# A change to a kernel

A Trainium2 kernel in raw Bass. Each change is traced through the code before it is run; then its result is given, and at the end why.

## The inputs

From the reference program:

~~~python
D_MODEL = 1024
BATCH = 1
SEQ = 512
DEPTH = 1
DEC_BATCH = 1
DEC_SEQ = 64
PAST_LEN = 512
CHUNK = 64
SSM_WIDTH = D_MODEL
SSM_GROUP = 16
SSM_GROUPS = SSM_WIDTH // SSM_GROUP
SSM_STATE = 64
N_HEADS = 16
HEAD_DIM = 64
N_KV_HEADS = 4
Q_PER_KV = N_HEADS // N_KV_HEADS
ATT_WIDTH = N_HEADS * HEAD_DIM
KV_WIDTH = N_KV_HEADS * HEAD_DIM
WINDOW = 128
WIN_CHUNKS = WINDOW // CHUNK
N_MEM = 256
X_HEADS = 4
X_HEAD_DIM = D_MODEL // X_HEADS
X_WIDTH = X_HEADS * X_HEAD_DIM
D_FF = 4 * D_MODEL
EPS = 1e-6
NEG_INF = -1e30
OFF_Q = SSM_WIDTH
OFF_K = OFF_Q + ATT_WIDTH
OFF_V = OFF_K + KV_WIDTH
OFF_GS = OFF_V + KV_WIDTH
OFF_GA = OFF_GS + D_MODEL
IN_WIDTH = OFF_GA + D_MODEL
kernel_name = "hybrid_s5_swa_streaming_step"
~~~

The reference program's inputs, by name, type and shape:

~~~text
x_prompt: float32 [1, 512, 1024]
x_sample: float32 [1, 64, 1024]
mem_prompt: float32 [1, 256, 1024]
cache_win_k: float32 [1, 1, 128, 4, 64]
cache_win_v: float32 [1, 1, 128, 4, 64]
state_ssm_re: float32 [1, 1, 64, 64]
state_ssm_im: float32 [1, 1, 64, 64]
cache_mem_k: float32 [1, 1, 256, 4, 256]
cache_mem_v: float32 [1, 1, 256, 4, 256]
norm_mix_pre: float32 [1, 1024]
norm_mix_post: float32 [1, 1024]
w_in: float32 [1, 1024, 4608]
ssm_a_re: float32 [1, 64, 64]
ssm_a_im: float32 [1, 64, 64]
ssm_log_dt: float32 [1, 64]
ssm_b_re: float32 [1, 64, 64, 16]
ssm_b_im: float32 [1, 64, 64, 16]
ssm_c_re: float32 [1, 64, 16, 64]
ssm_c_im: float32 [1, 64, 16, 64]
ssm_d: float32 [1, 1024]
w_glu: float32 [1, 1024, 1024]
attn_sinks: float32 [1, 16]
p_ssm: float32 [1, 1024, 1024]
p_att: float32 [1, 1024, 1024]
w_out: float32 [1, 1024, 1024]
norm_x_pre: float32 [1, 1024]
norm_x_post: float32 [1, 1024]
norm_mem: float32 [1, 1024]
w_xq: float32 [1, 1024, 1024]
w_xk: float32 [1, 1024, 1024]
w_xv: float32 [1, 1024, 1024]
w_xo: float32 [1, 1024, 1024]
norm_ff_pre: float32 [1, 1024]
norm_ff_post: float32 [1, 1024]
w_ff1: float32 [1, 1024, 4096]
w_ff2: float32 [1, 4096, 1024]
~~~

## The kernel

This version passes the check below. Parts that the changes do not touch are left out, as marked.

~~~python
import math
from contextlib import ExitStack
import concourse.bass as bass
from concourse import mybir
F32 = mybir.dt.float32
F32R = mybir.dt.float32r
I32 = mybir.dt.int32
ACT = mybir.ActivationFunctionType
ALU = mybir.AluOpType
AX = mybir.AxisListType
P = 128
D = 1024
KT = D // P
TP, TS = 512, 64
TT = TP + TS
HT = TT // 2
EPS = 1e-6
NMEM = 256
# ... lines 19 to 25 left out
PB = 4
# ... lines 27 to 31 left out
T_Z, T_PATT, T_GLU, T_PSSM, T_WOUT = 0, 36, 44, 52, 60
T_XK, T_XV, T_XQ, T_XO, T_FF = 68, 76, 84, 92, 100
QUARTERS = 4
T_END = T_FF + 16 * QUARTERS
AHEAD = 3
SSM_SLABS = {m: list(range(12 + 3 * m, 15 + 3 * m)) for m in range(8)}
G_MIX_PRE, G_MIX_POST, G_X_PRE, G_X_POST, G_MEM, G_FF_PRE, G_FF_POST, G_D = range(8)
# ... lines 39 to 42 left out
        self.eng, self.sem, self.base, self.k, self.i, self.per = eng, sem, 0, 0, None, 0
# ... lines 44 to 54 left out
def build(nc, a):
    ds = bass.ds
    ctx = ExitStack()
    with ctx:
        def at(off, name, shape, dt=F32):
            with ExitStack() as s:
                if off:
                    s.enter_context(nc.sbuf_tensor(f"below_{name}", [P, off // 4], F32))
                return s.enter_context(nc.sbuf_tensor(name, shape, dt))
        X0 = 5120
        A0 = X0 + KT * TT * 4
        W0 = A0 + 2 * KT * TT * 4
        N0 = W0 + 10 * KT * P * 4
        Z0 = N0 + 5 * TT * 4
        S0 = Z0 + 20 * TT * 4
        ident = at(0, "ident", [P, P])
        ones = at(512, "ones", [P, P])
        gains = at(1024, "gains", [P, 64])
        eps = at(1280, "eps", [P, 1])
# ... lines 74 to 85 left out
        memss = at(3840, "memss", [P, 8])
        mxw = at(3872, "mxw", [P, 8])
        xss = at(3904, "xss", [P, 3, 8])
# ... lines 89 to 95 stand in the diff
        wraw = [at(W0 + s * 4096, f"wraw{s}", [P, KT, P]) for s in range(2)]
        wH = [at(W0 + (2 + s) * 4096, f"wH{s}", [P, KT, P], F32R) for s in range(4)]
        wL = [at(W0 + (6 + s) * 4096, f"wL{s}", [P, KT, P], F32R) for s in range(4)]
        sq = at(N0, "sq", [P, 2, TT])
        raw = at(N0 + 2 * TT * 4, "raw", [P, 2, TT])
        acc = at(N0 + 4 * TT * 4, "acc", [P, TT])
        z = at(Z0, "z", [P, 20, TT])
        Q0 = Z0 + 8 * TT * 4
        q4 = at(Q0, "q4", [P, 4, TT // CH, 2 * CH])
        K0 = Z0 + 16 * TT * 4
# ... lines 106 to 112 left out
        def nxt(name, shape, dt=F32):
# ... lines 114 to 152 left out
        bias = nxt("bias", [P, 8, 192])
# ... lines 154 to 167 left out
        bH = at(S0, "bH", [P, KT, TT], F32R)
        bL = at(S0 + KT * TT * 4, "bL", [P, KT, TT], F32R)
# ... lines 170 to 174 left out
        memr = at(S0 + 46080, "memr", [P, D])
        rs = at(S0 + 50176, "rs", [P, TT])
        memn = at(N0 + 2 * TT * 4, "memn", [P, D])
        mk = at(S0, "mk", [P, 2, D])
        mv = at(S0 + 8192, "mv", [P, 2, D])
# ... lines 180 to 197 stand in the diff
        sp_ = ctx.enter_context(nc.psum_tensor("sp", [P, 4, 512], F32))
        x_copy = nc.dram_tensor("x_scratch", (P, KT * TT), F32).ap()
        gates = nc.dram_tensor("gates_scratch", (16, P, TT), F32).ap()
# ... lines 201 to 207 left out
        def sem(name):
            return ctx.enter_context(nc.semaphore(name))
# ... lines 210 to 218 left out
        w_loaded = [sem(f"w_loaded{s}") for s in range(2)]
# ... lines 220 to 225 left out
        smv_loaded = sem("smv_loaded")
        stored = sem("stored")
        state_stored = sem("state_stored")
        mem_stored = sem("mem_stored")
        wh_done = sem("wh_done")
        wl_done = sem("wl_done")
        gemm_done = sem("gemm_done")
        evac_act = sem("evac_act")
        evac_dve = sem("evac_dve")
        in_h = sem("in_h")
        in_l = sem("in_l")
# ... lines 237 to 256 left out
        rs_ready = sem("rs_ready")
# ... lines 258 to 314 left out
        xpt_cp = sem("xpt_cp")
        xo_ps = sem("xo_ps")
        ca_h = sem("ca_h")
# ... lines 318 to 323 stand in the diff
        yh_ready = sem("yh_ready")
        xtok_ps = sem("xtok_ps")
        xtok_cp = sem("xtok_cp")
        unit_ps = sem("unit_ps")
        ff2_evac = sem("ff2_evac")
# ... lines 329 to 336 left out
        w_of = {n: a[n][0].rearrange("(k p) c -> p k c", p=P)
                for n in ("w_in", "p_att", "w_glu", "p_ssm", "w_out", "w_xk", "w_xv", "w_xq", "w_xo", "w_ff1")}
        w_ff2 = a["w_ff2"][0].rearrange("(k p) c -> p k c", p=P)
        tok = [(i * P, min(P, TT - i * P)) for i in range(5)]
# ... lines 341 to 358 stand in the diff
        XD = {1: 0, 3: 8, 5: 16}
        SUM_BANK = {1: 0, 2: 0, 3: 2, 4: 2, 5: 2}
# ... lines 361 to 363 left out
        def _(sp):
            def load_w(t, s, src):
                if not isinstance(t, int) or t >= 2:
                    sp.wait_ge(wl_done, t - 1)
                sp.dma_start(wraw[s][:], src).then_inc(w_loaded[s], 16)
            for i, (t0, n) in enumerate(tok):
                src = a["x_prompt"][0, t0:t0 + n, :] if i < 4 else a["x_sample"][0]
                sp.dma_start(xin[0:n, i, :], src).then_inc(x_loaded[i], 16)
# ... lines 372 to 376 left out
            for i, name in enumerate(("ssm_a_re", "ssm_a_im", None, "state_ssm_re", "state_ssm_im")):
                if name:
                    src = a[name][0] if len(a[name].shape) == 3 else a[name][0, 0]
# ... lines 380 to 393 left out
            with sp.Fori(5, 18) as i:
                for j in range(2):
                    load_w(2 * i + j, j, w_of["w_in"][:, :, ds(256 * i + j * P, P)])
# ... lines 397 to 403 stand in the diff
                            for s in range(2):
                                sp.wait_ge(gate_stored[s], 16 * 8)
# ... lines 406 to 415 left out
                    if (t0 == T_PSSM and j >= 6) or (t0 == T_WOUT and j < 2):
                        n = (6 + j if t0 == T_PSSM else 14 + j)
                        sp.wait_ge(gsig_ready, n - 1)
                        sp.dma_start(gate[:, n % 2], gates[n - 8]).then_inc(gate_loaded[n % 2], 16)
                    if t0 == T_WOUT and j in (0, 3):
                        i = j // 3
# ... lines 422 to 433 stand in the diff
                    load_w(T_FF + 16 * q + j, j % 2, w_of["w_ff1"][:, :, 1024 * q + j * P:1024 * q + (j + 1) * P])
                for j in range(8):
                    c, i = j // 4, j % 4
                    t = T_FF + 8 + 16 * q + j
                    sp.wait_ge(wl_done, t - 1)
                    sp.dma_start(wraw[j % 2][:].rearrange("p (k a) c -> p k (a c)", k=2),
                                 w_ff2[:, 8 * q + 2 * i:8 * q + 2 * i + 2, 512 * c:512 * c + 512]).then_inc(w_loaded[j % 2], 16)
            for u in range(4):
                if u == 3:
                    sp.wait_ge(yh_ready, 1)
                    sp.dma_start(a["y_sample"][0], oh[0:TS].rearrange("p c x -> p (c x)")).then_inc(stored, 16)
                sp.wait_ge(y_ready, u + 1)
                sp.dma_start(a["y_prompt"][0][u * P:(u + 1) * P, :], oT[:, u, :]).then_inc(stored, 16)
# ... lines 447 to 450 left out
        def _(pool):
# ... lines 452 to 547 left out
            def add_square(n, k):
                pool.wait_ge(sq_ready, SQUARES[n] + k + 1)
                g.tensor_tensor(acc[:], acc[:], sq[:, k % 2], ALU.add).then_inc(sq_used, 1)
                pool.wait_ge(sq_used, ADDS[n] + k)
            def add_x(first, k):
                pool.wait_ge(x_part, first + k + 1)
                g.tensor_tensor(x[:, k, :], x[:, k, :], raw[:, k % 2, :], ALU.add).then_inc(x_done, 1)
            for k in range(1, KT):
                add_square(1, k)
            pool.wait_ge(x_back, 16)
            for k in range(KT):
                add_x(0, k)
# ... lines 560 to 569 stand in the diff
                else:
                    pool.wait_ge(ff2_evac, 37 + u)
                g.tensor_tensor(o_tile(u, c), o_tile(u, 0) if c == 0 else s_tile(u), gff[:, 512 * c:512 * c + 512], ALU.mult) \
                 .then_inc(gained, 1)
            pool.wait_ge(gff_loaded, 16)
            for c in range(2):
                for u in range(4):
                    gain(u, c)
# ... lines 578 to 584 stand in the diff
            s_ = nc.scalar
            def split_h(t, j):
                w, s = j % 2, j % 4
                act.wait_ge(w_loaded[w], 8 * (t - w) + 16)
                if not isinstance(t, int) or t >= 4:
                    act.wait_ge(gemm_done, t - 3)
                s_.activation(wH[s][:], wraw[w][:], ACT.Copy).then_inc(wh_done, 1)
            def result(j):
                return gp[:, 2 * (j % 2):2 * (j % 2) + 2, 0:HT]
            def halves(ap):
                return ap.rearrange("p (h c) -> p h c", h=2)
            act.dma_start(gmix[:], a["norm_mix_pre"][0].partition_broadcast(P)).then_inc(gmix_loaded, 16)
# ... lines 597 to 606 left out
            def row_h(i):
                t0, n = tok[i]
# ... lines 609 to 624 left out
            def square(n, src, k):
                if k == 0:
                    if n > 1:
                        act.wait_ge(sum_ps, n - 1)
                    s_.activation(acc[:], src, ACT.Square).then_inc(sq_ready, 1)
                else:
                    if k > 2:
                        act.wait_ge(sq_used, ADDS[n] + k - 2)
                    s_.activation(sq[:, k % 2], src, ACT.Square).then_inc(sq_ready, 1)
            def square_for_pe(src, k):
                if k >= 2:
                    act.wait_ge(x4_used, k - 1)
                s_.activation(sq[:, k % 2], src, ACT.Square).then_inc(sq_ready, 1)
            def root(n):
                act.wait_ge(sum_ps, n)
                s_.activation(rms[0:TG, 0, 0:NTG], sp_[0:TG, SUM_BANK[n], HT:HT + NTG], ACT.Sqrt, bias=eps[0:TG, 0:1], scale=1.0 / D) \
                  .then_inc(root_ready, 1)
            def keep_rstd(n, i):
                act.wait_ge(rstd_ps, n)
                s_.activation(halves(rs[:]), sp_[:, 0:2, 0:HT], ACT.Copy).then_inc(rs_ready, 1)
            def cut_x(gain, k):
                s_.activation(aH[:, k, :], x[:, k, :], ACT.Copy, scale=gains[:, 8 * gain + k:8 * gain + k + 1]).then_inc(in_h, 1)
# ... lines 647 to 875 left out
            def evac_mem(t, j):
# ... lines 877 to 879 left out
                dst = mkT[:, j, :] if t < T_XV else mvT[:, j % 2, :]
                s_.activation(dst, gp[:, 2 * (j % 2), 0:NMEM], ACT.Copy).then_inc(evac_act, 1)
            for j in range(16):
# ... lines 883 to 885 left out
                if 2 <= j < 2 + KT:
                    act.wait_ge(x_done, j - 1)
# ... lines 888 to 891 left out
                if j == 14:
                    keep_rstd(2, 1)
            for i in range(4):
                act.wait_ge(smk_ps, i + 1)
                s_.activation(smkT[:, 2 * i:2 * i + 2, :],
                              sp_[:, 2 + i % 2, :].rearrange("p (k c) -> p k c", k=2), ACT.Copy).then_inc(smk_cp, 1)
# ... lines 898 to 905 stand in the diff
                if i >= 2:
                    act.wait_ge(xpt_ps, 2 * i - 2)
                for h in range(4):
                    last = s_.activation(pc[i % 2][0:n, h, :], gp[0:n, 2 * (i % 2) + h // 2, (h % 2) * NMEM:(h % 2 + 1) * NMEM],
                                         ACT.Exp, bias=negm[0:n, i % 2, h:h + 1], scale=1.0 / 16,
                                         accum_out=den[0:n, i % 2, h:h + 1])
                last.then_inc(xp_ready, 1)
            def cross_out(i):
                t0, n = tok[i]
# ... lines 915 to 917 left out
                s_.activation(ptc[:, 0:2, :, 0:n].rearrange("p h m q -> p (h m) q"),
                              sp_[:, 0, :].rearrange("p (i q) -> p i q", i=4)[:, :, 0:n], ACT.Copy).then_inc(xpt_cp, 1)
                act.wait_ge(xpt_ps, 2 * i + 2)
                s_.activation(ptc[:, 2:4, :, 0:n].rearrange("p h m q -> p (h m) q"),
                              sp_[:, 1, :].rearrange("p (i q) -> p i q", i=4)[:, :, 0:n], ACT.Copy).then_inc(xpt_cp, 1)
# ... lines 923 to 948 stand in the diff
                                     accum_out=tst[:, c, u:u + 1])
# ... lines 950 to 975 stand in the diff
                        split_h(t + AHEAD, j + AHEAD)
            for u in range(4):
# ... lines 978 to 987 left out
        def _(dve):
            seq = Chain(dve, dve_seq)
            v = nc.vector
            def split_l(t, j):
                w, s = j % 2, j % 4
                dve.wait_ge(wh_done, t + 1)
                v.tensor_tensor(wL[s][:], wraw[w][:], wH[s][:], ALU.subtract).then_inc(wl_done, 1)
            def result(j):
                return gp[:, 2 * (j % 2):2 * (j % 2) + 2, 0:HT]
            def halves(ap):
                return ap.rearrange("p (h c) -> p h c", h=2)
# ... lines 999 to 1042 left out
            def inverse(n):
                dve.wait_ge(root_ready, n)
                v.reciprocal(rms[0:TG, 1, 0:NTG], rms[0:TG, 0, 0:NTG]).then_inc(rinv_ready, 1)
# ... lines 1046 to 1048 left out
            def cut_x(gain, k):
                n_in[0] += 1
                dve.wait_ge(in_h, n_in[0])
                v.scalar_tensor_tensor(aL[:, k, :], x[:, k, :], gains[:, 8 * gain + k:8 * gain + k + 1], aH[:, k, :],
                                       ALU.mult, ALU.subtract).then_inc(in_l, 1)
# ... lines 1054 to 1059 left out
            def post_norm_with_pool(n, gain, pre, between=None):
                inverse(n)
                dve.wait_ge(rstd_ps, n)
                for k in range(KT):
                    if k >= 2:
                        dve.wait_ge(x_done, XD[n] + k - 1)
                    scaled(n, gain, k).then_inc(x_part, 1)
                    if between:
                        between(k)
                    if k:
                        cut_x(pre, k - 1)
                cut_x(pre, KT - 1)
# ... lines 1072 to 1337 left out
            for i in range(5):
                if i < 4:
                    cross_norm(i + 1)
                if i < 3:
                    cross_max(i + 2)
# ... lines 1343 to 1359 stand in the diff
                u = UNITS[n]
                if n < 4:
                    dve.wait_ge(unit_ps, 8 * q + 4 * c + n + 1)
                else:
                    dve.wait_ge(gemm_done, T_FF + 16 * q + 8 + 4 * c + 4)
                dst = s_tile(u) if q == 3 and c == 1 else o_tile(u, c)
                if q == 0:
                    v.tensor_copy(dst, FF2_BANK[c][u]).then_inc(ff2_evac, 1)
                else:
                    v.tensor_tensor(dst, o_tile(u, c), FF2_BANK[c][u], ALU.add).then_inc(ff2_evac, 1)
            def finish_unit(u, roots):
                dve.wait_ge(root5_ready, roots)
                if u == "h":
                    seq(v.reciprocal(tst[0:TS, 4, 4:5], tst[0:TS, 3, 4:5]))
                    v.scalar_tensor_tensor(oh[0:TS], sp_[0:TS, 2:4, :], tst[0:TS, 4, 4:5],
                                           gff[0:TS].rearrange("p (c x) -> p c x", c=2), ALU.mult, ALU.mult).then_inc(th_ready, 1)
                else:
                    seq(v.reciprocal(tst[:, 4, u:u + 1], tst[:, 3, u:u + 1]))
# ... lines 1378 to 1395 stand in the diff
                for j in range(8):
                    t = T_FF + 8 + 16 * q + j
                    if q < QUARTERS - 1 or j + AHEAD < 8:
                        split_l(t + AHEAD, j + AHEAD)
# ... lines 1400 to 1404 left out
            v.tensor_scalar(tst[0:TS, 2, 4:5], tst[0:TS, 0, 4:5], 1.0 / D, EPS, ALU.mult, ALU.add).then_inc(bias5_ready, 1)
# ... lines 1406 to 1416 left out
        def _(pe):
            mm = nc.tensor.matmul
            tr = nc.tensor.transpose
            def gemm(t, j, xh, xl, free, ready=None, cols=((0, HT), (HT, HT)), middle=None):
                pe.wait_ge(wl_done, t + 1)
                if free is not None:
                    pe.wait_ge(*free)
                s, b = j % 4, 2 * (j % 2)
                for k in range(KT):
                    if middle and k == KT // 2:
                        middle()
                    if ready is not None:
                        pe.wait_ge(in_l, ready + k + 1)
                    for w, y in ((wH[s], xh), (wH[s], xl), (wL[s], xh)):
                        for h, (c0, n) in enumerate(cols):
                            last = mm(gp[:, b + h, 0:n], w[:, k, :], y[:, k, c0:c0 + n],
                                      start=(k == 0 and w is wH[s] and y is xh),
                                      stop=(k == KT - 1 and w is wL[s]))
                last.then_inc(gemm_done, 1)
# ... lines 1436 to 1464 left out
            def sums(n):
                pe.wait_ge(sq_used, ADDS[n] + KT - 1)
                for i in range(NTG):
                    last = mm(sp_[0:TG, SUM_BANK[n], HT + i:HT + i + 1], acc[:, i * TG:(i + 1) * TG], ones[:, 0:1], start=True, stop=True)
                last.then_inc(sum_ps, 1)
            def sum_on_pe(n, k):
                pe.wait_ge(sq_ready, SQUARES[n] + k + 1)
                for i in range(NTG):
                    last = mm(sp_[0:TG, SUM_BANK[n], HT + i:HT + i + 1], sq[:, k % 2, i * TG:(i + 1) * TG], ones[:, 0:1],
                              start=(k == 0 and i == 0), stop=(k == KT - 1 and i == NTG - 1), skip_group_check=True)
                last.then_inc(x4_used, 1) if k < KT - 1 else last.then_inc(sum_ps, 1)
            def spread(n):
                pe.wait_ge(rinv_ready, n)
                for i in range(NTG):
                    last = mm(sp_[:, i // 3, (i % 3) * TG:(i % 3 + 1) * TG], rms[0:TG, 1, i:i + 1].broadcast_to([TG, P]),
                              ident[0:TG, 0:TG], start=True, stop=True)
                last.then_inc(rstd_ps, 1)
# ... lines 1482 to 1712 left out
            for j in range(8):
                free = (evac_dve, 16 + j - 1) if j < 2 else (evac_act, ACT_BEFORE[T_WOUT] + j - 1)
# ... lines 1715 to 1717 left out
            def kv_turn(i):
# ... lines 1719 to 1721 left out
                src = mkT[:, i, :] if i < 8 else mvT[:, i % 2, :]
# ... lines 1723 to 1735 left out
            for i in range(4):
# ... lines 1737 to 1740 left out
                for k in range(2):
                    for m in range(2):
# ... lines 1743 to 1751 stand in the diff
                if i < 2:
                    pe.wait_ge(evac_dve, DVE_BEFORE[T_XO])
                else:
                    pe.wait_ge(xp_ready, i - 1)
                for h in range(4):
                    for d in range(2):
                        last = mm(gp[0:n, 2 * (i % 2) + h // 2, (h % 2) * NMEM:(h % 2 + 1) * NMEM],
                                  xq[:, 2 * h + d, t0:t0 + n], keys[:, 2 * h + d, :], start=(d == 0), stop=(d == 1))
                last.then_inc(xs_ps, 1)
# ... lines 1761 to 1766 stand in the diff
                        pe.wait_ge(xpt_cp, 2 * i - 1 + half)
                    for h in range(2):
                        for m in range(2):
                            last = tr(sp_[:, half, (2 * h + m) * P:(2 * h + m) * P + n],
# ... lines 1771 to 1775 left out
                if i:
                    pe.wait_ge(ca_l, i)
                for k in range(KT):
                    for m in range(2):
                        last = mm(sp_[:, 2 + k // 4, (k % 4) * P:(k % 4) * P + n], vals[:, m, k * P:(k + 1) * P],
# ... lines 1781 to 1845 stand in the diff
                pe.wait_ge(fold_ready, 1)
                pe.wait_ge(ff2_evac, 35 if c == 0 else 36)
                mm(sp_[0:TS, 2 + c, :], fold[:, 0:TS], oh[:, 0, :] if c == 0 else s1h[:], start=True, stop=True).then_inc(fold_ps, 1)
            def ff2(q, c):
                if c == 0:
# ... lines 1851 to 1857 stand in the diff
                for i in range(4):
                    t = T_FF + 16 * q + 8 + 4 * c + i
                    s = (4 * c + i) % 4
                    pe.wait_ge(wl_done, t + 1)
                    order = [(kk, n) for kk in range(2) for n in range(5)] if i < 3 else [(kk, n) for n in range(5) for kk in range(2)]
                    for kk, n in order:
                        k, u = 2 * i + kk, UNITS[n]
                        if q == 3 and (c, i, n, kk) in ((1, 1, 0, 0), (1, 3, 4, 0)):
# ... lines 1866 to 1879 stand in the diff
                    last.then_inc(gemm_done, 1)
            for q in range(QUARTERS):
# ... lines 1882 to 1904 left out
    for name, shape in _OUTS:
# ... lines 1906 to 1909 left out
~~~

## The check

Each version is built for the chip and then run in the instruction-level simulator with its race detector on. The run must end, and the outputs must be finite and agree with the reference within bounds. A version can fail by a data race, a semaphore race, a deadlock, NaN or inf, wrong values, a read of memory that it has not written, or a refusal by the build. The simulator fills memory that was never written with NaN and refuses most reads of bytes that still belong to an earlier tile.

## Change 1, to the kernel above

~~~diff
--- before.py
+++ after.py
@@ -89,7 +89,8 @@
         rms = at(4032, "rms", [P, 2, 8])
         magic = at(4096, "magic", [P, 2])
         tst = at(4128, "tst", [P, 6, 5])
-        fold = at(4352, "fold", [P, P])
+        nst = at(4256, "nst", [P, 8, 5])
+        fold = at(4608, "fold", [P, P])
         x = at(X0, "x", [P, KT, TT])
         aH = at(A0, "aH", [P, KT, TT], F32R)
         aL = at(A0 + KT * TT * 4, "aL", [P, KT, TT], F32R)
@@ -180,18 +181,24 @@
         mkT = at(S0 + 16384, "mkT", [P, KT, NMEM])
         smk = at(S0 + 24576, "smk", [P, 2, D])
         mvT = at(S0 + 32768, "mvT", [P, 2, NMEM])
-        smkT = at(Q0, "smkT", [P, KT, NMEM])
-        smv = at(Q0 + 8192, "smv", [P, 2, D])
+        smkT = at(K0, "smkT", [P, KT, NMEM])
+        smv = at(N0, "smv", [P, 2, D])
         xq = at(Z0, "xq", [P, KT, TT])
         pc = [at(S0 + 32768 + b * 4096, f"pc{b}", [P, 4, NMEM]) for b in range(2)]
         ptc = at(S0 + 40960, "ptc", [P, 4, 2, P])
         oT = at(Z0, "oT", [P, 4, D])
-        oh = at(Z0 + 4 * D * 4, "oh", [P, 2, 512])
-        xT = at(Z0 + 5 * D * 4, "xT", [P, 5, D])
-        gff = at(S0 + 36864, "gff", [P, D])
-        fH = at(S0, "fH", [P, KT, TT + TS], F32R)
-        fL = at(S0 + KT * (TT + TS) * 4, "fL", [P, KT, TP], F32R)
-        dump = at(A0, "dump", [P, 10, 512])
+        xT = at(Q0, "xT", [P, 4, D])
+        oh = at(S0 + 40960, "oh", [P, 2, 512])
+        xh = at(S0 + 46080, "xh", [P, D])
+        fH = at(A0, "fH", [P, KT, TT + TS], F32R)
+        fL = at(A0 + KT * (TT + TS) * 4, "fL", [P, KT, TP], F32R)
+        g3 = at(X0, "g3", [P, D])
+        g4 = at(X0 + 4096, "g4", [P, D])
+        gff = at(X0 + 8192, "gff", [P, D])
+        ndump = at(X0 + 12288, "ndump", [P, D])
+        h0s = at(N0, "h0s", [P, 512])
+        h1s = at(N0 + 2048, "h1s", [P, 512])
+        dump = at(S0, "dump", [P, 10, 512])
         s1 = at(N0, "s1", [P, 4, 512])
         s1h = at(N0 + 8192, "s1h", [P, 512])
         gp = ctx.enter_context(nc.psum_tensor("gp", [P, 4, 512], F32))
@@ -318,6 +325,21 @@
         ca_l = sem("ca_l")
         x_done = sem("x_done")
         gff_loaded = sem("gff_loaded")
+        g3_loaded = sem("g3_loaded")
+        g4_loaded = sem("g4_loaded")
+        xo_unit = sem("xo_unit")
+        og_ready = sem("og_ready")
+        hc_ready = sem("hc_ready")
+        ss0_ready = sem("ss0_ready")
+        ss1_ready = sem("ss1_ready")
+        r3_ready = sem("r3_ready")
+        x2_ready = sem("x2_ready")
+        ss4_ready = sem("ss4_ready")
+        r4_ready = sem("r4_ready")
+        xnr_ready = sem("xnr_ready")
+        rows_ps = sem("rows_ps")
+        bh_done = sem("bh_done")
+        bl_done = sem("bl_done")
         fold_ready = sem("fold_ready")
         fold_ps = sem("fold_ps")
         th_ready = sem("th_ready")
@@ -341,18 +363,35 @@
         UNITS = ("h", 0, 1, 2, 3)
         FF2_BANK = ({"h": gp[:, 0, :], 0: sp_[:, 0, :], 1: sp_[:, 1, :], 2: sp_[:, 2, :], 3: sp_[:, 3, :]},
                     {"h": gp[:, 0, :], 0: gp[:, 1, :], 1: gp[:, 2, :], 2: gp[:, 3, :], 3: sp_[:, 0, :]})
-        FF1_PAIR = [["g0", "g1", "s", "g0", "g1", "s", "g0", "g1"]] + [["s", "g0", "g1", "s", "g0", "g1", "s", "g1"]] * 3
+        ROWS = (0, 1, "h", 2, 3)
+        XO_BANK = ({"h": gp[:, 0, :], 0: gp[:, 1, :], 1: gp[:, 2, :], 2: gp[:, 3, :], 3: sp_[:, 0, :]},
+                   {0: sp_[:, 1, :], 1: sp_[:, 2, :], "h": gp[:, 0, :], 2: sp_[:, 3, :], 3: gp[:, 1, :]})
+        ROW_BANKS = {0: sp_[:, 0:2], 1: sp_[:, 2:4], "h": sp_[:, 0:2], 2: sp_[:, 2:4], 3: sp_[:, 0:2]}
+        FF1_PAIR = [[None, None, None, None, "g0", "g1", "s", "g1"]] + [["s", "g0", "g1", "s", "g0", "g1", "s", "g1"]] * 3
         PAIR = {"g0": gp[:, 0:2], "g1": gp[:, 2:4], "s": sp_[:, 2:4]}
-        X_TILES = {(0, 4): 0, (1, 2): 1, (1, 5): 2, (2, 2): 3, (2, 5): "h"}
+        def xo_done(c, u):
+            if u == "h" and c < 2:
+                return (fold_ps, c + 1)
+            order = UNITS if c == 0 else ROWS
+            n = order.index(u)
+            return (xo_unit, 4 * c + n + 1) if n < 4 else (gemm_done, T_XO + 4 * c + 4)
+        def x_row(u):
+            return xh[0:TS] if u == "h" else xT[:, u, :]
+        def o_row(u):
+            return oh[0:TS].rearrange("p c x -> p (c x)") if u == "h" else oT[:, u, :]
+        def stat(i, u):
+            return nst[0:TS, i, 4:5] if u == "h" else nst[:, i, u:u + 1]
+        def row_tokens(u):
+            return (TP, TS) if u == "h" else (u * P, P)
         def o_tile(u, c):
             return oh[:, c, :] if u == "h" else oT[:, u, 512 * c:512 * c + 512]
         def s_tile(u):
             return s1h[:] if u == "h" else s1[:, u, :]
         row_ps = [sp_[:, 0:2], sp_[:, 2:4], gp[:, 2:4], sp_[:, 0:2], sp_[:, 2:4]]
-        IN_X0, IN_ATT, IN_Y, IN_Y2, IN_MIX, IN_X1, IN_X2, IN_FF = (8 * n for n in range(8))
+        IN_X0, IN_ATT, IN_Y, IN_Y2, IN_MIX, IN_X1, IN_FF = (8 * n for n in range(7))
         N_RAW = 16
         ACT_BEFORE = {T_Z: 0, T_PATT: 36, T_GLU: 36, T_PSSM: 44, T_WOUT: 44, T_XK: 52, T_XQ: 68}
-        DVE_BEFORE = {T_Z: 0, T_PATT: 0, T_GLU: 8, T_PSSM: 8, T_WOUT: 16, T_XK: 16, T_XQ: 16, T_XO: 24, T_FF: 32}
+        DVE_BEFORE = {T_Z: 0, T_PATT: 0, T_GLU: 8, T_PSSM: 8, T_WOUT: 16, T_XK: 16, T_XQ: 16, T_XO: 24, T_FF: 24}
         TG = 96
         NTG = TT // TG
         ADDS = {1: 0, 2: 7, 3: 14, 5: 21}
@@ -397,7 +436,13 @@
             for t0, name in ((T_PATT, "p_att"), (T_GLU, "w_glu"), (T_PSSM, "p_ssm"), (T_WOUT, "w_out"), (T_XK, "w_xk"),
                              (T_XV, "w_xv"), (T_XQ, "w_xq"), (T_XO, "w_xo")):
                 for j in range(8):
-                    load_w(t0 + j, j % 2, w_of[name][:, :, j * P:(j + 1) * P])
+                    if t0 == T_XO:
+                        c, i = j // 4, j % 4
+                        sp.wait_ge(wl_done, t0 + j - 1)
+                        sp.dma_start(wraw[j % 2][:].rearrange("p (k a) c -> p k (a c)", k=2),
+                                     w_of[name][:, 2 * i:2 * i + 2, 512 * c:512 * c + 512]).then_inc(w_loaded[j % 2], 16)
+                    else:
+                        load_w(t0 + j, j % 2, w_of[name][:, :, j * P:(j + 1) * P])
                     if t0 == T_PATT and j >= 3:
                         load_gate = j - 3
                         if load_gate == 0:
@@ -422,12 +467,16 @@
                         if i == 1:
                             sp.wait_ge(memr_used, 1)
                         sp.dma_start(memr[:], a["mem_prompt"][0, i * P:(i + 1) * P, :]).then_inc(mem_loaded[i], 16)
-                    if t0 == T_XO and j == 5:
-                        sp.wait_ge(gemm_done, T_XO + 1)
-                        sp.dma_start(gff[:], a["norm_ff_post"][0].partition_broadcast(P)).then_inc(gff_loaded, 16)
+                    if t0 == T_XO and j == 4:
+                        sp.wait_ge(xtok_cp, 5)
+                        for dst, vec, done in ((g3, "norm_x_post", g3_loaded), (g4, "norm_ff_pre", g4_loaded),
+                                                (gff, "norm_ff_post", gff_loaded)):
+                            sp.dma_start(dst[:], a[vec][0].partition_broadcast(P)).then_inc(done, 16)
                     if t0 == T_XK and j == 4:
                         sp.wait_ge(gemm_done, T_XK)
                         sp.dma_start(smk[:], a["cache_mem_k"][0, 0].rearrange("(m p) h d -> p m (h d)", p=P)).then_inc(smk_loaded, 16)
+                    if t0 == T_XQ and j == 5:
+                        sp.wait_ge(rs_ready, 1)
                         sp.dma_start(smv[:], a["cache_mem_v"][0, 0].rearrange("(m p) h d -> p m (h d)", p=P)).then_inc(smv_loaded, 16)
             for q in range(QUARTERS):
                 for j in range(8):
@@ -560,10 +609,6 @@
                 if k >= 2:
                     add_square(2, k - 1)
             add_square(2, KT - 1)
-            for k in range(1, KT):
-                add_square(3, k)
-            for k in range(KT):
-                add_x(8, k)
             def gain(u, c):
                 if c == 0:
                     pool.wait_ge(ssq_ready, u + 1)
@@ -578,7 +623,7 @@
                     if c and u == 2:
                         pool.wait_ge(th_ready, 1)
                         y = oh[0:TS].rearrange("p c x -> p (c x)")
-                        g.tensor_tensor(y, y, xT[0:TS, 4, :], ALU.add).then_inc(yh_ready, 1)
+                        g.tensor_tensor(y, y, x_row("h"), ALU.add).then_inc(yh_ready, 1)
         @block.scalar
         def _(act):
             seq = Chain(act, act_seq)
@@ -898,8 +943,14 @@
             act.wait_ge(kvt_cp, 16)
             act.dma_start(a["mem_k_prompt"][0, 0].rearrange("(m p) h d -> p m (h d)", p=P), mk[:]).then_inc(mem_stored, 16)
             act.dma_start(a["mem_v_prompt"][0, 0].rearrange("(m p) h d -> p m (h d)", p=P), mv[:]).then_inc(mem_stored, 16)
+            def x_copy_tok(u, n):
+                act.wait_ge(xtok_ps, n + 1)
+                rows = row_tokens(u)[1]
+                s_.activation(x_row(u).rearrange("p (b c) -> p b c", b=2), sp_[0:rows, 0:2, :], ACT.Copy).then_inc(xtok_cp, 1)
             for j in range(8):
                 split_h(T_XQ + j + AHEAD, j + AHEAD)
+                if 2 <= j < 7:
+                    x_copy_tok(ROWS[j - 2], j - 2)
             def cross_soft(i):
                 n = tok[i][1]
                 act.wait_ge(xm_ready, i + 1)
@@ -923,26 +974,62 @@
                 if i < 3:
                     cross_soft(i + 2)
                 act.wait_ge(xo_ps, i + 1)
-                s_.activation(aH[:, :, t0:t0 + n].rearrange("p (b k) q -> p b k q", b=2),
+                s_.activation(fH[:, :, t0:t0 + n].rearrange("p (b k) q -> p b k q", b=2),
                               sp_[:, 2:4, :].rearrange("p b (k q) -> p b k q", k=4)[:, :, :, 0:n], ACT.Copy).then_inc(ca_h, 1)
             cross_soft(0)
             cross_soft(1)
             for i in range(5):
                 cross_out(i)
-            for j in range(8):
+            def square_out(c, u, n):
+                act.wait_ge(*xo_done(c, u))
+                src = XO_BANK[c][u] if u != "h" else gp[0:TS, 2 + c, :]
+                done, i = ((ss0_ready, 0), (ss1_ready, 1))[c]
+                s_.activation(ndump[0:src.shape[0], 0:512], src, ACT.Square, accum_out=stat(i, u)).then_inc(done, 1)
+                act.wait_ge(done, n)
+            def out_root(u, n):
+                square_out(1, u, n)
+                s_.activation(stat(3, u), stat(1, u), ACT.Sqrt, bias=stat(2, u), scale=1.0 / D).then_inc(r3_ready, 1)
+            def x2_root(u, n):
+                act.wait_ge(x2_ready, n)
+                rows = row_tokens(u)[1]
+                s_.activation(ndump[0:rows], x_row(u), ACT.Square, accum_out=stat(5, u)).then_inc(ss4_ready, 1)
+                act.wait_ge(ss4_ready, n)
+                s_.activation(stat(6, u), stat(5, u), ACT.Sqrt, bias=eps[0:rows, 0:1], scale=1.0 / D).then_inc(r4_ready, 1)
+            def rows_h(u, n):
+                act.wait_ge(rows_ps, n)
+                t0, rows = row_tokens(u)
+                s_.activation(bH[:, :, t0:t0 + rows].rearrange("p (b k) q -> p b k q", b=2),
+                              ROW_BANKS[u].rearrange("p b (k q) -> p b k q", k=4)[:, :, :, 0:rows], ACT.Copy).then_inc(bh_done, 1)
+            for j in range(5):
                 split_h(T_XO + j + AHEAD, j + AHEAD)
-                act.wait_ge(evac_dve, DVE_BEFORE[T_XO] + j + 1)
-                square(3, o[:, j, :], j)
-            root(3)
-            for k in range(KT):
-                act.wait_ge(x_done, 8 + k + 1)
-                cut_x(G_FF_PRE, k)
-                square_for_pe(x[:, k, :], k)
-            root(4)
-            keep_rstd(4, 2)
+            for u in range(4):
+                square_out(0, u, u + 1)
+            seq(s_.activation(nst[:, 2, 0:4], nst[:, 0, 0:4], ACT.Identity, bias=eps[:, 0:1], scale=1.0 / D))
+            split_h(T_FF, 0)
+            square_out(0, "h", 5)
+            seq(s_.activation(stat(2, "h"), stat(0, "h"), ACT.Identity, bias=eps[0:TS, 0:1], scale=1.0 / D))
+            split_h(T_FF + 1, 1)
+            act.wait_ge(mem_stored, 16 * 2)
+            out_root(0, 1)
+            x2_root(0, 1)
+            out_root(1, 2)
+            out_root("h", 3)
+            rows_h(0, 1)
+            x2_root(1, 2)
+            out_root(2, 4)
+            x2_root("h", 3)
+            rows_h(1, 2)
+            x2_root(2, 4)
+            split_h(T_FF + 2, 2)
+            out_root(3, 5)
+            rows_h("h", 3)
+            x2_root(3, 5)
+            rows_h(2, 4)
+            split_h(T_FF + 3, 3)
+            rows_h(3, 5)
             def square_unit(u, c):
                 if u == "h":
-                    act.wait_ge(fold_ps, c + 1)
+                    act.wait_ge(fold_ps, c + 3)
                     return s_.activation(dump[0:TS, 5 * c + 4, :], sp_[0:TS, 2 + c, :], ACT.Square, accum_out=tst[0:TS, c, 4:5])
                 act.wait_ge(ff2_evac, 32 + 5 * c + u)
                 return s_.activation(dump[:, 5 * c + u, :], o_tile(u, 0) if c == 0 else s_tile(u), ACT.Square,
@@ -950,26 +1037,16 @@
             def root_unit(i, n):
                 s_.activation(tst[0:n, 3, i:i + 1], tst[0:n, 1, i:i + 1], ACT.Sqrt, bias=tst[0:n, 2, i:i + 1], scale=1.0 / D) \
                   .then_inc(root5_ready, 1)
-            def x_copy_tok(u, n):
-                act.wait_ge(xtok_ps, n + 1)
-                if u == "h":
-                    s_.activation(xT[0:TS, 4, :].rearrange("p (b c) -> p b c", b=2), sp_[0:TS, 0:2, :], ACT.Copy).then_inc(xtok_cp, 1)
-                else:
-                    s_.activation(xT[:, u, :].rearrange("p (b c) -> p b c", b=2), sp_[:, 0:2, :], ACT.Copy).then_inc(xtok_cp, 1)
-            act.wait_ge(mem_stored, 16 * 2)
-            n_x = 0
             for q in range(QUARTERS):
                 for j in range(8):
                     t = T_FF + 16 * q + j
-                    split_h(t + AHEAD, j + AHEAD)
+                    if q or j:
+                        split_h(t + AHEAD, j + AHEAD)
                     act.wait_ge(evac_dve, DVE_BEFORE[T_FF] + 8 * q + j + 1)
                     act.wait_ge(in_l, IN_FF + 8 * q + j - 1)
                     s_.activation(sq[:, j % 2], raw[:, j % 2], ACT.Square).then_inc(raw_ready, 1)
                     act.wait_ge(raw_ready, N_RAW + 8 * q + j + 1)
                     s_.activation(fH[:, j, 0:TT], sq[:, j % 2], ACT.Copy).then_inc(in_h, 1)
-                    if (q, j) in X_TILES:
-                        x_copy_tok(X_TILES[q, j], n_x)
-                        n_x += 1
                 for j in range(8):
                     t = T_FF + 8 + 16 * q + j
                     if q < QUARTERS - 1 or j + AHEAD < 8:
@@ -1343,17 +1420,71 @@
                 t0, n = tok[i]
                 dve.wait_ge(ca_h, i + 1)
                 c = slice(t0, t0 + n)
-                v.tensor_tensor(aL[:, :, c].rearrange("p (b k) q -> p b k q", b=2),
+                dst = fL[:, :, c] if i < 4 else fH[:, :, TT:TT + TS]
+                v.tensor_tensor(dst.rearrange("p (b k) q -> p b k q", b=2),
                                 sp_[:, 2:4, :].rearrange("p b (k q) -> p b k q", k=4)[:, :, :, 0:n],
-                                aH[:, :, c].rearrange("p (b k) q -> p b k q", b=2), ALU.subtract).then_inc(ca_l, 1)
-            for j in range(8):
+                                fH[:, :, c].rearrange("p (b k) q -> p b k q", b=2), ALU.subtract).then_inc(ca_l, 1)
+            def out_gain(c, u):
+                dve.wait_ge(*xo_done(c, u))
+                src = XO_BANK[c][u] if u != "h" else gp[0:TS, 2 + c, :]
+                v.tensor_tensor(o_row(u)[:, 512 * c:512 * c + 512], src, g3[0:src.shape[0], 512 * c:512 * c + 512], ALU.mult) \
+                 .then_inc(og_ready, 1)
+            def half_copy(c):
+                dve.wait_ge(xo_unit, 1 if c == 0 else 7)
+                v.tensor_copy((h0s, h1s)[c][:], gp[:, 0, :]).then_inc(hc_ready, 1)
+            def row_x2(u, n):
+                dve.wait_ge(r3_ready, n)
+                seq(v.reciprocal(stat(4, u), stat(3, u)))
+                dve.wait_ge(og_ready, {0: 6, 1: 7, 2: 8, "h": 9, 3: 10}[u])
+                v.scalar_tensor_tensor(x_row(u), o_row(u), stat(4, u), x_row(u), ALU.mult, ALU.add).then_inc(x2_ready, 1)
+            def row_xn(u, n):
+                dve.wait_ge(r4_ready, n)
+                seq(v.reciprocal(stat(7, u), stat(6, u)))
+                rows = row_tokens(u)[1]
+                v.scalar_tensor_tensor(o_row(u), x_row(u), stat(7, u), g4[0:rows], ALU.mult, ALU.mult).then_inc(xnr_ready, 1)
+            def rows_l(u, n):
+                dve.wait_ge(bh_done, n)
+                t0, rows = row_tokens(u)
+                v.tensor_tensor(bL[:, :, t0:t0 + rows].rearrange("p (b k) q -> p b k q", b=2),
+                                ROW_BANKS[u].rearrange("p b (k q) -> p b k q", k=4)[:, :, :, 0:rows],
+                                bH[:, :, t0:t0 + rows].rearrange("p (b k) q -> p b k q", b=2), ALU.subtract).then_inc(bl_done, 1)
+            for j in range(5):
                 split_l(T_XO + j + AHEAD, j + AHEAD)
-                dve.wait_ge(gemm_done, T_XO + j + 1)
-                v.tensor_copy(halves(o[:, j, :]), result(j)).then_inc(evac_dve, 1)
-            dve.wait_ge(evac_dve, DVE_BEFORE[T_FF])
-            post_norm_with_pool(3, G_X_POST, G_FF_PRE)
-            inverse(4)
-            dve.wait_ge(rs_ready, 2)
+            for h in range(2):
+                last = v.tensor_tensor(fold[:, 64 * h:64 * h + 64], ident[:, 64 * h:64 * h + 64], ident[:, 64 - 64 * h:128 - 64 * h], ALU.add)
+            last.then_inc(fold_ready, 1)
+            dve.wait_ge(xtok_cp, 5)
+            half_copy(0)
+            dve.wait_ge(g3_loaded, 16)
+            for u in range(4):
+                out_gain(0, u)
+            split_l(T_FF, 0)
+            out_gain(0, "h")
+            split_l(T_FF + 1, 1)
+            out_gain(1, 0)
+            row_x2(0, 1)
+            out_gain(1, 1)
+            half_copy(1)
+            dve.wait_ge(g4_loaded, 16)
+            row_xn(0, 1)
+            row_x2(1, 2)
+            out_gain(1, 2)
+            rows_l(0, 1)
+            row_xn(1, 2)
+            out_gain(1, "h")
+            row_x2("h", 3)
+            rows_l(1, 2)
+            row_x2(2, 4)
+            row_xn("h", 3)
+            out_gain(1, 3)
+            row_x2(3, 5)
+            split_l(T_FF + 2, 2)
+            row_xn(2, 4)
+            rows_l("h", 3)
+            row_xn(3, 5)
+            split_l(T_FF + 3, 3)
+            rows_l(2, 4)
+            rows_l(3, 5)
             def pair(q, j):
                 return PAIR[FF1_PAIR[q][j]][:, :, 0:HT]
             def evac_unit(q, c, n):
@@ -1378,18 +1509,19 @@
                     dve.wait_ge(gained, 5 + u)
                     v.scalar_tensor_tensor(oT[:, u, :], oT[:, u, :], tst[:, 4, u:u + 1], xT[:, u, :], ALU.mult, ALU.add) \
                      .then_inc(y_ready, 1)
-            for h in range(2):
-                last = v.tensor_tensor(fold[:, 64 * h:64 * h + 64], ident[:, 64 * h:64 * h + 64], ident[:, 64 - 64 * h:128 - 64 * h], ALU.add)
-            last.then_inc(fold_ready, 1)
             for q in range(QUARTERS):
                 for j in range(8):
                     t = T_FF + 16 * q + j
                     dve.wait_ge(gemm_done, t + 1)
                     if j >= 2:
                         dve.wait_ge(raw_ready, N_RAW + 8 * q + j - 1)
-                    v.scalar_tensor_tensor(halves(raw[:, j % 2]), pair(q, j), 0.0, halves(rs[:]), ALU.max, ALU.mult) \
-                     .then_inc(evac_dve, 1)
-                    split_l(t + AHEAD, j + AHEAD)
+                    if q == 0 and j < 4:
+                        v.tensor_scalar(raw[:, j % 2, 0:256], gp[:, j, 0:256], 0.0, None, ALU.max)
+                        v.tensor_scalar(raw[:, j % 2, 256:TT], sp_[:, j, 0:320], 0.0, None, ALU.max).then_inc(evac_dve, 1)
+                    else:
+                        v.tensor_scalar(halves(raw[:, j % 2]), pair(q, j), 0.0, None, ALU.max).then_inc(evac_dve, 1)
+                    if q or j:
+                        split_l(t + AHEAD, j + AHEAD)
                     dve.wait_ge(in_h, n_in[0] + 8 * q + j + 1)
                     v.tensor_tensor(fH[:, j, TT:TT + TS], sq[:, j % 2, TP:TT], fH[:, j, TP:TT], ALU.subtract)
                     v.tensor_tensor(fL[:, j, :], sq[:, j % 2, 0:TP], fH[:, j, 0:TP], ALU.subtract).then_inc(in_l, 1)
@@ -1743,9 +1875,19 @@
                         c = (2 * i + k) * P
                         last = tr(sp_[:, 2 + i % 2, (2 * k + m) * P:(2 * k + m + 1) * P], smk[:, m, c:c + P], ident[:])
                 last.then_inc(smk_ps, 1)
+            def turn_x(u, n):
+                pe.wait_ge(rs_ready, 1)
+                if n:
+                    pe.wait_ge(xtok_cp, n)
+                t0, rows = row_tokens(u)
+                for k in range(KT):
+                    last = tr(sp_[0:rows, k // 4, (k % 4) * P:(k % 4 + 1) * P], x[:, k, t0:t0 + rows], ident[:])
+                last.then_inc(xtok_ps, 1)
             for j in range(8):
                 free = (evac_act, ACT_BEFORE[T_XQ] + j - 1) if j < 2 else (evac_dve, DVE_BEFORE[T_XQ] + j - 1)
                 gemm(T_XQ + j, j, aH, aL, free, IN_X1 if j == 0 else None)
+                if 1 <= j < 6:
+                    turn_x(ROWS[j - 1], j - 1)
             def cross_scores(i):
                 t0, n = tok[i]
                 keys = mkT if i < 4 else smkT
@@ -1761,6 +1903,8 @@
             def cross_mix(i):
                 n = tok[i][1]
                 vals = mv if i < 4 else smv
+                if i == 4:
+                    pe.wait_ge(smv_loaded, 16)
                 pe.wait_ge(xn_ready, i + 1)
                 for half in range(2):
                     if i:
@@ -1781,65 +1925,127 @@
                                   ptc[:, k // 2, m, 0:n], start=(m == 0), stop=(m == 1))
                 last.then_inc(xo_ps, 1)
             pe.wait_ge(smk_cp, 4)
-            pe.wait_ge(smv_loaded, 16)
             cross_scores(0)
             cross_scores(1)
             for i in range(5):
                 cross_mix(i)
             pe.wait_ge(ca_l, 5)
             pe.wait_ge(xp_ready, 5)
-            for j in range(8):
-                free = None if j < 2 else (evac_dve, DVE_BEFORE[T_XO] + j - 1)
-                gemm(T_XO + j, j, aH, aL, free)
-            sums(3)
-            spread(3)
+            def by_token(dst, s, k, kk, u):
+                if u == "h":
+                    passes = [(fH[:, k, TP:TT + TS], w) for w in (wH[s], wL[s])]
+                else:
+                    c0 = slice(u * P, (u + 1) * P)
+                    passes = [(fH[:, k, c0], wH[s]), (fH[:, k, c0], wL[s]), (fL[:, k, c0], wH[s])]
+                for m, (y, w) in enumerate(passes):
+                    wk = w[:].rearrange("p k c -> p (k c)")[:, 512 * kk:512 * kk + 512]
+                    last = mm(dst, y, wk, start=(k == 0 and m == 0), stop=(k == KT - 1 and m == len(passes) - 1))
+                return last
+            def fold_half(c):
+                pe.wait_ge(fold_ready, 1)
+                pe.wait_ge(hc_ready, c + 1)
+                pe.wait_ge(og_ready, 2 + c)
+                pe.wait_ge(ss0_ready, 2 + c)
+                mm(gp[0:TS, 2 + c, :], fold[:, 0:TS], (h0s, h1s)[c][:], start=True, stop=True).then_inc(fold_ps, 1)
+            def turn_row(u, n):
+                pe.wait_ge(xnr_ready, n)
+                if u == 1:
+                    pe.wait_ge(ss1_ready, 4)
+                if n >= 3:
+                    pe.wait_ge(bl_done, n - 2)
+                rows = row_tokens(u)[1]
+                for k in range(KT):
+                    last = tr(ROW_BANKS[u][:, k // 4, (k % 4) * P:(k % 4) * P + rows], o_row(u)[:, k * P:(k + 1) * P], ident[0:rows, 0:rows])
+                last.then_inc(rows_ps, 1)
+            for i in range(4):
+                pe.wait_ge(wl_done, T_XO + i + 1)
+                for kk, n in [(kk, n) for kk in range(2) for n in range(5)] if i < 3 else [(kk, n) for n in range(5) for kk in range(2)]:
+                    last = by_token(XO_BANK[0][UNITS[n]], i, 2 * i + kk, kk, UNITS[n])
+                    if i == 3 and kk == 1 and n < 4:
+                        last.then_inc(xo_unit, 1)
+                last.then_inc(gemm_done, 1)
+            for i in range(2):
+                pe.wait_ge(wl_done, T_XO + 4 + i + 1)
+                if i == 1:
+                    fold_half(0)
+                for kk in range(2):
+                    for u in (0, 1, 2, "h", 3):
+                        if i == 0 and kk == 0 and u == "h":
+                            pe.wait_ge(hc_ready, 1)
+                        if i == 0 and kk == 0 and u == 3:
+                            pe.wait_ge(og_ready, 1)
+                            pe.wait_ge(ss0_ready, 1)
+                        last = by_token(XO_BANK[1][u], i, 2 * i + kk, kk, u)
+                last.then_inc(gemm_done, 1)
+            pe.wait_ge(wl_done, T_XO + 8)
+            for n, u in enumerate(ROWS):
+                for i in range(2, 4):
+                    if u == 2 and i == 3:
+                        fold_half(1)
+                        turn_row(0, 1)
+                    for kk in range(2):
+                        last = by_token(XO_BANK[1][u], i, 2 * i + kk, kk, u)
+                last.then_inc(xo_unit, 1) if n < 4 else last.then_inc(gemm_done, 2)
+            turn_row(1, 2)
+            def first_ff1(j, h):
+                c0, n = ((0, 256), (256, 320))[h]
+                d = (gp, sp_)[h][:, j, 0:n]
+                for k in range(KT):
+                    for w, y in ((wH[j], bH), (wH[j], bL), (wL[j], bH)):
+                        last = mm(d, w[:, k, :], y[:, k, c0:c0 + n], start=(k == 0 and w is wH[j] and y is bH),
+                                  stop=(k == KT - 1 and w is wL[j]))
+                if h:
+                    last.then_inc(gemm_done, 1)
+            pe.wait_ge(bl_done, 2)
+            for j in range(4):
+                pe.wait_ge(wl_done, T_FF + j + 1)
+                if j == 1:
+                    pe.wait_ge(og_ready, 10)
+                    pe.wait_ge(ss1_ready, 5)
+                if j == 2:
+                    pe.wait_ge(og_ready, 5)
+                    pe.wait_ge(ss0_ready, 5)
+                first_ff1(j, 0)
+                if j < 3:
+                    turn_row(ROWS[j + 2], j + 3)
+            pe.wait_ge(bl_done, 5)
+            for j in range(4):
+                first_ff1(j, 1)
             EV = DVE_BEFORE[T_FF]
             def parts(q, j, ks):
                 t = T_FF + 16 * q + j
                 s, d = j % 4, PAIR[FF1_PAIR[q][j]]
                 for k in ks:
-                    for w, y in ((wH[s], aH), (wH[s], aL), (wL[s], aH)):
+                    for w, y in ((wH[s], bH), (wH[s], bL), (wL[s], bH)):
                         for h in range(2):
                             last = mm(d[:, h, 0:HT], w[:, k, :], y[:, k, h * HT:(h + 1) * HT],
-                                      start=(k == 0 and w is wH[s] and y is aH),
+                                      start=(k == 0 and w is wH[s] and y is bH),
                                       stop=(k == KT - 1 and w is wL[s]))
                 if ks[-1] == KT - 1:
                     last.then_inc(gemm_done, 1)
             def begin(q, j):
                 pe.wait_ge(wl_done, T_FF + 16 * q + j + 1)
                 p = FF1_PAIR[q][j]
+                if q == 0:
+                    pe.wait_ge(evac_dve, EV + {4: 2, 5: 4, 6: 4, 7: 6}[j])
+                    return
                 before = [i for i in range(j) if FF1_PAIR[q][i] == p]
                 if before:
                     pe.wait_ge(evac_dve, EV + 8 * q + before[-1] + 1)
-                elif q == 0:
-                    pe.wait_ge(evac_dve, EV)
                 else:
                     pe.wait_ge(ff2_evac, 10 * (q - 1) + {"s": 5, "g0": 7, "g1": 9}[p])
-            def turn_x(u, n):
-                pe.wait_ge(rs_ready, 2)
-                if n:
-                    pe.wait_ge(xtok_cp, n)
-                t0, n = (TP, TS) if u == "h" else (u * P, P)
-                for k in range(KT):
-                    last = tr(sp_[0:n, k // 4, (k % 4) * P:(k % 4 + 1) * P], x[:, k, t0:t0 + n], ident[:])
-                last.then_inc(xtok_ps, 1)
             def ff1(q):
+                if q == 0:
+                    for j in range(4, 8):
+                        begin(q, j)
+                        parts(q, j, range(KT))
+                    return
                 for j in range(2):
                     begin(q, j)
                 for k in range(KT):
-                    if q == 0:
-                        pe.wait_ge(in_l, IN_X2 + k + 1)
                     for j in range(2):
                         parts(q, j, [k])
-                    if q == 0:
-                        sum_on_pe(4, k)
-                if q == 0:
-                    spread(4)
                 for j in range(2, 8):
-                    if (q, j) in X_TILES:
-                        if q:
-                            pe.wait_ge(ff2_evac, 10 * q)
-                        turn_x(X_TILES[q, j], list(X_TILES).index((q, j)))
                     begin(q, j)
                     parts(q, j, range(KT))
             def fold_rows(c):
@@ -1851,7 +2057,6 @@
                     pe.wait_ge(evac_dve, EV + 8 * q + 7)
                     if q:
                         pe.wait_ge(ff2_evac, 10 * q)
-                    pe.wait_ge(xtok_cp, (1, 3, 5, 5)[q])
                 else:
                     pe.wait_ge(evac_dve, EV + 8 * q + 8)
                     pe.wait_ge(ff2_evac, 10 * q + 2)
@@ -1866,14 +2071,7 @@
                             fold_rows(0 if i == 1 else 1)
                         if c == 0 and (n == 0 or i == 3):
                             pe.wait_ge(in_l, IN_FF + 8 * q + k + 1)
-                        if u == "h":
-                            passes = [(fH[:, k, TP:TT + TS], w) for w in (wH[s], wL[s])]
-                        else:
-                            c0 = slice(u * P, (u + 1) * P)
-                            passes = [(fH[:, k, c0], wH[s]), (fH[:, k, c0], wL[s]), (fL[:, k, c0], wH[s])]
-                        for m, (y, w) in enumerate(passes):
-                            wk = w[:].rearrange("p k c -> p (k c)")[:, 512 * kk:512 * kk + 512]
-                            last = mm(FF2_BANK[c][u], y, wk, start=(k == 0 and m == 0), stop=(k == KT - 1 and m == len(passes) - 1))
+                        last = by_token(FF2_BANK[c][u], s, k, kk, u)
                         if k == KT - 1:
                             if n < 4:
                                 last.then_inc(unit_ps, 1)
~~~

### Trace

1. Inventory, hunk by hunk.
   - Constants: adds `nst` at 4256, moves `fold` to 4608.
   - Tiles: moves `smkT` (K0), `smv` (N0), `xT` (Q0), `oh`, `fH`/`fL` (A0), `gff` and `dump`. Adds `xh`, `g3`, `g4`, `ndump`, `h0s`, `h1s`.
   - Semaphores: 15 new ones, `xo_unit` to `bl_done`.
   - Tables: `XO_BANK`, `ROW_BANKS`, `FF1_PAIR[0]`; `IN_FF` 56→48; `DVE_BEFORE[T_FF]` 32→24.
   - SP: XO weights in [2,512] blocks, three gain loads, later `smv` load.
   - Pool: norm-3 adds removed; the last add reads `x_row("h")`.
   - ACT: x copied by token during XQ; squares, roots and `rows_h` replace norms 3 and 4.
   - DVE: `fL` output of cross attention, gains, `row_x2`, `row_xn`, `rows_l`, new FF1 evacuation.
   - PE: `turn_x` in XQ, by-token XO, fold, row transposes, split first FF1 tiles.

2. Bytes. A0=23552, W0=60416, N0=101376, Z0=112896, Q0=131328, K0=149760, S0=158976. `tst` ends at 4248, `nst` spans 4256..4416, and `fold` spans 4608..5120, exactly X0. `fH` (20480) plus `fL` (16384) ends at W0. `xT` ends at 147712, below K0; `smkT` ends at 157952, below S0. `bL` ends at S0+36864; `oh` spans S0+40960..45056; `xh` spans S0+46080..50176, where `rs` begins. `ndump` ends at X0+16384. No two tiles alive together overlap here.

3. Can `smv` at N0 land on live `sq`, `raw` or `memn`? SP waits `rs_ready` 1, behind `rstd_ps` 2. `sums(2)` needs all `sq_used`, and the squares need `x_done`. The norm-2 users are finished. The reader now has `pe.wait_ge(smv_loaded, 16)` at i == 4. Closed, as far as printed lines go.

4. `turn_x` runs after XQ gemms 1..5 and reuses `sp_` 0:2. Its first write waits `rs_ready` 1, after ACT read the spread rstd. PE at j=n+1 waits `xtok_cp` n, which ACT gives in iteration n+1 after a split needing `gemm_done` T_XQ+n+1, already reached. No cycle. The last copy precedes `cross_soft(0)` on ACT, so `cross_mix(0)` cannot overwrite bank 0 early: it waits `xn_ready` 1, which needs that softmax.

5. `g3`, `g4`, `gff` and `ndump` replace x. SP waits `xtok_cp` 5. The transposes follow gemm T_XQ, which waited for every DVE cut through `in_l`. ACT writes `ndump` after its own copies. Each square waits on its own semaphore before the next one writes.

6. XO operands. `fH` gets columns 0:576 from ACT. DVE writes `fL` for i<4 and `fH[:, :, TT:TT+TS]` for i=4. PE waits `ca_l` 5. The "h" pass takes 128 columns, high then low, and the fold adds the row halves. Weight slots: c=0 tiles use slots 0..3 and c=1 tiles use them again; `split_h(T_XO+7)` waits `gemm_done` T_XO+4. `split_h(T_FF)` waits T_XO+5, given by c=1, i=0. T_FF+2 waits T_XO+7, met by the final `then_inc(gemm_done, 2)`. The Trainium skill speaks of compute increments of 1; whether a builder objects to 2 is a small open point.

7. Bank reuse in XO. In c=1, "h" rewrites gp0 after `hc_ready` 1; u=3 rewrites gp1 after `og_ready` 1 and `ss0_ready` 1. Fold 0 writes gp2 (old c0 u1) after og 2, ss0 2; fold 1 writes gp3 (old u2) after og 3, ss0 3 and `hc_ready` 2. `half_copy(1)` waits `xo_unit` 7 = 4 + rows 0, 1, "h". `xo_done(1,2)` gives 8 and `xo_done(1,3)` gives T_XO+8. All counts agree.

8. Deadlock at `turn_row(0, 1)` inside row 2? It needs `xnr_ready` 1. ACT reaches `out_root(0)` after T_XO+6 and fold 0, both earlier on PE. DVE's gains make og 4, 5, 6, so `row_x2(0,1)` passes, then `x2_root`, then `row_xn(0,1)`. Before that DVE needs `xo_unit` 6 and 7, which PE gave before row 2. It runs on.

9. Middle: `turn_row(1,2)` writes sp 2:4 and needs `ss1_ready` 4 (row 2) and `xnr_ready` 2; DVE did `out_gain(1,2)` before `row_xn(1,2)`. ACT's `out_root("h",3)` needs `fold_ps` 2, already issued. `rows_l(1,2)` needs `bh_done` 2, after `x2_root("h",3)`, whose `row_x2("h",3)` stands earlier on DVE with og 9. Closed.

10. Last rows: PE waits `bl_done` 2, computes tile 0 on tokens 0:256 in gp0, then turns "h" after `bl_done` 1. Tile 1 waits og 10 and ss1 5 for gp1; tile 2 waits og 5 and ss0 5 for gp2; gp3 is free by og 10, ss1 5. `turn_row(3,5)` needs `bl_done` 3; DVE has `rows_l("h",3)` and `row_xn(3,5)` before `split_l(T_FF+3)`. `first_ff1(j, 1)` starts after `bl_done` 5, so no row bank is still read.

11. Does `bH` overwrite an outgoing `mk` or `mv`? ACT waits `mem_stored` 32 first. `mkT`, `smk` and `pc` under `bL` have been consumed before XO. `dump` over `bH` begins at `ff2_evac` 32 or `fold_ps` 3, after the last FF1 read.

12. FF1, q=0: tiles 0..3 are read as 256+320 columns. Tile 4 waits EV+2 for gp0:2, tile 5 EV+4, tile 6 EV+4 for sp 2:4, tile 7 EV+6. EV=24 fits XO no longer incrementing `evac_dve`. `IN_FF`=48 fits one removed group of eight. The split at j=0 is skipped on both engines, since T_FF+3 was split before. Leaving out `rs` is right, since the rows carry `stat(7, u)` and `g4`. `fold_ps` waits become `c + 3`, matching two earlier folds.

13. Same-engine reads after writes: `stat` roots wait `ss*_ready` or use `seq`; `row_x2` waits `og_ready`; `row_xn` waits `r4_ready`, which follows `x2_ready`. Closed.

14. Are ACT and DVE ordered on an XO bank? `square_out(0,0)` and `out_gain(0,0)` both wait `xo_unit` 2 and read gp1; nothing orders them. Both are reads, so the bytes cannot race. The Trainium skill says that ScalarE and VectorE reads of one bank and quadrant still collide on the chip. Elsewhere `ca_h` before `ca_l` and `bh_done` before `rows_l` serialise such pairs. This remains open: it fails only if the checker counts two reads as a bank conflict. A conventional race detector needs a write.

15. Weighing. The counts, slots and byte ranges close. The riskiest new write is the row transpose into sp banks still carrying XO results, closed by `xnr_ready`, `ss1_ready` 4 and `bl_done`. The chief doubt is the unordered ACT/DVE reads of step 14, a bank conflict if counted; after it come unseen tiles at Q0 and the increment of 2. The forecast is a pass.

Verdict before the run: it passes the check (chance of passing: 67 in 100).

### Result

The version failed with a data race.

~~~text
PsumBankConflict: PSUM bank conflict (core 0): DVE READ(gp) and the earlier Activation READ(gp) both use PSUM bank 1, partitions 0-31, and nothing orders them: the earlier instruction is Activation instruction #641 and engine DVE is only synchronized with Activation instructions through #640.
Prior Instruction I-2068 : ACT Activation wait:S[xo_unit]>=2 out=[dt.float32@ndump_set:[[1024, 128], [1, 512]], dt.float32@nst_set:[[40, 128], [1, 1]]] in=[dt.float32@gp_set+512:[[2048, 128], [1, 512]], 0, 1, 0] func=ActivationFunctionType.Square  update:S[ss0_ready]++1
Current Instruction I-3728 : DVE TensorTensor wait:S[xo_unit]>=2 out=[dt.float32@oT_set:[[4096, 128], [1, 512]]] in=[dt.float32@gp_set+512:[[2048, 128], [1, 512]], dt.float32@g3_set:[[1024, 128], [1, 512]]] op=AluOpType.mult  update:S[og_ready]++1
~~~

## Trying a fix

Step 14 found it: Activation #641, `square_out(0, 0)`, and DVE I-3728, `out_gain(0, 0)`, read `gp` bank 1 after `xo_unit` 2, while DVE is synchronized only through #640. All ten gain and square pairs need an order; waiting inside `out_gain` on `ss0_ready` or `ss1_ready` supplies it.

~~~diff
--- before.py
+++ after.py
@@ -1427,4 +1427,6 @@
             def out_gain(c, u):
                 dve.wait_ge(*xo_done(c, u))
+                order = (0, 1, 2, 3, "h") if c == 0 else ROWS
+                dve.wait_ge((ss0_ready, ss1_ready)[c], order.index(u) + 1)
                 src = XO_BANK[c][u] if u != "h" else gp[0:TS, 2 + c, :]
                 v.tensor_tensor(o_row(u)[:, 512 * c:512 * c + 512], src, g3[0:src.shape[0], 512 * c:512 * c + 512], ALU.mult) \
~~~

Each gain now follows the square of its own unit: counts 1 to 5 follow ACT's order 0, 1, 2, 3, "h" and then `ROWS`. The tightest new waits are `out_gain(1, 2)` for `ss1_ready` 4 and `out_gain(1, 3)` for 5; ACT needs only `x2_ready` 2 and 4 before them, which DVE gives earlier. No cycle shows. A later fault hidden by this one is the main risk. Chance of passing: 82 in 100.

The patched version passed the check.

The pass confirms that the added waits end the conflict. The version was not run on a chip. The patch cures the fault by keeping each gain from overlapping its own square. The forecast's "ACT needs only `x2_ready` 2 and 4" is false: ACT also needs, among others, `fold_ps` 2 and `rows_ps` 1 before `ss1_ready` 4, and `rows_ps` 2 before `ss1_ready` 5. These close no cycle, since what they need from DVE stands earlier on DVE than the gain that waits. `out_gain(1, "h")` was already ordered through `bh_done` 1, so its wait adds nothing.

## Why change 1 failed

The deciding rule stands in the Trainium skill's PSUM page, and the check applies it: two engines on one bank and quadrant must be ordered, reads against reads included. Before the change only DVE read the XO result from PSUM; ACT waited for `evac_dve` and squared the SBUF copy `o`.

The skill reports that overlapping ScalarE and VectorE reads raised `PSUM_COLLISION` on 20 of 20 executes and mostly returned wrong data.

On a chip. A chip would be exposed too. This kernel was not run on a chip.

The trace in hindsight. Step 14 cited the skill's warning and then set it aside with "A conventional race detector needs a write". Nothing printed supported that. The check's failure list names a data race and nowhere exempts two reads, and the PSUM page makes two reads a collision. Its "so the bytes cannot race" is also wrong in effect, since colliding readers mostly get wrong data. Step 15 repeated the mistake by ranking this as a doubt below a pass.

Step 7 checked the wait counts and that PE's next write to a bank waited for that bank's readers, as with og 2 and ss0 2 before fold 0. It never compared the two readers with each other. Step 14's own contrast pointed the right way: `rows_l` waits for `bh_done`, whereas `out_gain` had no wait on the square.

Step 6's doubt about `then_inc(gemm_done, 2)` did not decide anything: the patched version keeps that line and passed the check. Step 1 counts 15 new semaphores rightly but names the wrong range: they run from `g3_loaded` to `bl_done`. That slip decided nothing either.

To carry over. When a change lets ScalarE and VectorE both read a PSUM result, check for each bank and quadrant that one read is ordered after the other, by a direct wait or through a chain of waits. A shared wait on the TensorE producer orders neither reader against the other.
